# A change to a kernel

A Trainium2 kernel in Tile. Each change is traced through the code before it is run; then its result is given, and at the end why.

## The inputs

From the reference program:

~~~python
D_MODEL = 2048
BATCH = 1
SEQ = 256
DEPTH = 1
CONV_CH = D_MODEL
CONV_K = 3
N_HEADS = 16
N_KV_HEADS = 4
GROUP = N_HEADS // N_KV_HEADS
HEAD_DIM = 128
CMP_LEN = 32
CMP_STRIDE = 16
CMP_HIDDEN = 2 * HEAD_DIM
SLC_LEN = 64
SLC_TOPN = 16
WINDOW = 512
Q_BLOCK = 128
D_FF = 4 * D_MODEL
PLE_DIM = 256
REL_BUCKETS = 32
REL_EXACT = REL_BUCKETS // 2
REL_MAX_DIST = 4096
LN_EPS = 1e-5
NEG_INF = -1e30
FORCE_SCORE = 1e9
DN_ALPHA = (2 * DEPTH) ** 0.25
DN_BETA = (8 * DEPTH) ** -0.25
kernel_name = "hybrid_conv_nsa_gated_block"
_drawn_inputs = setup_inputs
def setup_inputs(seed: int = 0) -> dict:
    key = jax.random.key(seed)
    ks = jax.random.split(key, 24)
    f32 = jnp.float32
    n_in = sum(_in_sizes())
    kv_flat = CMP_LEN * HEAD_DIM
    def nrm(k, shape, scale):
        return jax.random.normal(k, shape, f32) * scale
    return {
        "x": nrm(ks[0], (BATCH, SEQ, D_MODEL), 1.0),
        "p": nrm(ks[1], (DEPTH, BATCH, SEQ, PLE_DIM), 1.0),
        "w_in": nrm(ks[2], (DEPTH, D_MODEL, n_in), D_MODEL ** -0.5),
        "conv_w": nrm(ks[3], (DEPTH, CONV_K, CONV_CH), CONV_K ** -0.5),
        "cmp_pe_k": nrm(ks[4], (DEPTH, CMP_LEN, HEAD_DIM), 0.1),
        "cmp_w1_k": nrm(ks[5], (DEPTH, kv_flat, CMP_HIDDEN), kv_flat ** -0.5),
        "cmp_w2_k": nrm(ks[6], (DEPTH, CMP_HIDDEN, HEAD_DIM), CMP_HIDDEN ** -0.5),
        "cmp_pe_v": nrm(ks[7], (DEPTH, CMP_LEN, HEAD_DIM), 0.1),
        "cmp_w1_v": nrm(ks[8], (DEPTH, kv_flat, CMP_HIDDEN), kv_flat ** -0.5),
        "cmp_w2_v": nrm(ks[9], (DEPTH, CMP_HIDDEN, HEAD_DIM), CMP_HIDDEN ** -0.5),
        "w_conv_out": nrm(ks[10], (DEPTH, CONV_CH, D_MODEL), CONV_CH ** -0.5),
        "w_attn_out": nrm(ks[11], (DEPTH, N_HEADS * HEAD_DIM, D_MODEL), (N_HEADS * HEAD_DIM) ** -0.5),
        "w_mix_out": nrm(ks[12], (DEPTH, D_MODEL, D_MODEL), DN_BETA * D_MODEL ** -0.5),
        "ln1_g": 1.0 + nrm(ks[13], (DEPTH, D_MODEL), 0.02),
        "ln1_b": nrm(ks[14], (DEPTH, D_MODEL), 0.02),
        "w_mlp_up": nrm(ks[15], (DEPTH, D_MODEL, D_FF), D_MODEL ** -0.5),
        "w_mlp_down": nrm(ks[16], (DEPTH, D_FF, D_MODEL), DN_BETA * D_FF ** -0.5),
        "w_ple": nrm(ks[17], (DEPTH, PLE_DIM, D_MODEL), DN_BETA * PLE_DIM ** -0.5),
        "w_ple_gate": nrm(ks[18], (DEPTH, D_MODEL, D_MODEL), D_MODEL ** -0.5),
        "ln2_g": 1.0 + nrm(ks[19], (DEPTH, D_MODEL), 0.02),
        "ln2_b": nrm(ks[20], (DEPTH, D_MODEL), 0.02),
        "rel_bias": nrm(ks[21], (REL_BUCKETS, N_HEADS), 0.5),
    }
def setup_inputs(seed=0):
    import zlib
    import numpy as np
    out = dict(_drawn_inputs(seed))
    spreads = {}
    factors = {'cmp_pe_k': 8.0,
     'cmp_w1_k': 3.63,
     'cmp_w2_k': 3.706,
     'cmp_pe_v': 7.024,
     'ln1_g': 2.72,
     'ln1_b': 2.735,
     'ln2_g': 2.912,
     'ln2_b': 2.87,
     'rel_bias': 2.74}
    for name, (base, spread) in spreads.items():
        noise = np.random.default_rng([zlib.crc32(name.encode()), seed]).standard_normal(out[name].shape)
        drawn = base * np.exp(spread * noise) if base else spread * noise
        out[name] = __import__('jax').numpy.asarray(drawn.astype(out[name].dtype))
    for name, factor in factors.items():
        out[name] = (out[name] * factor).astype(out[name].dtype)
    return out
~~~

## The kernel

This version passes the check below. Parts that the changes do not touch are left out, as marked.

~~~python
from contextlib import ExitStack, nullcontext
import numpy as np
import concourse.bass as bass
import concourse.tile as tile
from concourse import mybir
from concourse._compat import with_exitstack
from concourse.masks import make_identity
F32 = mybir.dt.float32
F32R = mybir.dt.float32r
AF = mybir.ActivationFunctionType
ALU = mybir.AluOpType
AX = mybir.AxisListType
P = 128
T = 256
NT = T // P
D = 2048
KT = D // P
DFF = 4 * D
NH, NKV, HD = 16, 4, 128
CMP_LEN, CMP_STRIDE = 32, 16
NCMP = (T - CMP_LEN) // CMP_STRIDE + 1
HID = 2 * HD
NB = 32
PLE = 256
LN_EPS = 1e-5
NEG = -1e30
ALPHA = 2.0 ** 0.25
SCALE = HD ** -0.5
GELU_C = 0.7978845608028654
LOG_STARTS = (16, 23, 32, 46, 64, 91, 128, 182)
C_BG, C_CG, C_HX, C_Q = 0, D, 2 * D, 3 * D
C_KC, C_VC, C_KS, C_VS, C_KW, C_VW = (4 * D + 512 * i for i in range(6))
C_NG = 4 * D + 512 * 6
C_MA = C_NG + 3 * NH
C_MB = C_MA + D
@with_exitstack
def block_kernel(ctx: ExitStack, tc: tile.TileContext, x, p, w_in, conv_w, cmp_pe_k, cmp_w1_k, cmp_w2_k,
# ... lines 38 to 40 left out
    x, p, w_in, conv_w, w_conv_out, w_attn_out, w_mix_out, w_mlp_up, w_mlp_down, w_ple, w_ple_gate, out = (
        a[0] for a in (x, p, w_in, conv_w, w_conv_out, w_attn_out, w_mix_out, w_mlp_up, w_mlp_down, w_ple,
                       w_ple_gate, out))
    p = p[0]
    const = ctx.enter_context(tc.tile_pool(name="const", bufs=1))
    big = ctx.enter_context(tc.tile_pool(name="big", bufs=1))
    wp = ctx.enter_context(tc.tile_pool(name="wp", bufs=1))
    dram = ctx.enter_context(tc.tile_pool(name="dram", bufs=1, space=bass.MemoryType.DRAM))
    psum = ctx.enter_context(tc.tile_pool(name="psum", bufs=1, space=bass.MemoryType.PSUM))
    def f32(ap):
        return ap.bitcast(F32)
    def after(ins):
        return tc.issue_after(ins) if ins is not None else nullcontext()
    def split(src, hi, lo):
        last_hi[0] = nc.scalar.activation(hi, src, AF.Copy).ins
        last_lo[0] = nc.vector.tensor_sub(lo, src, f32(hi)).ins
        return last_lo[0]
    last_hi, last_lo, last_whi, last_wlo, last_raw = [None], [None], [None], [None], [None]
    def on_rows(src):
        return src.rearrange("(k p) n -> p k n", p=P)
    def wchunk(src, nk, n, behind=None):
        raw = wp.tile([P, nk, n], F32, tag="raw", name="raw", bufs=4)
        last_raw[0] = nc.sync.dma_start(raw, src).ins
        hi = wp.tile([P, nk, n], F32R, tag="whi", name="whi", bufs=4)
        lo = wp.tile([P, nk, n], F32R, tag="wlo", name="wlo", bufs=3)
        low, high = behind if isinstance(behind, tuple) else (behind, None)
        with after(high):
            last_whi[0] = nc.scalar.activation(hi, raw, AF.Copy).ins
        with after(low):
            last_wlo[0] = nc.vector.tensor_sub(lo, raw, f32(hi)).ins
        return hi, lo
    def wstat(src, c0, mov, evac, r0=0, nk=4, ahead=None, behind=None, ps=None):
        apart = ps is not None
        if not apart:
            ps = [mm([P, 2, T]) for _ in range(2)]
        for k0 in range(0, KT, nk):
            hi, lo = wchunk(on_rows(src[r0 + k0 * P:r0 + (k0 + nk) * P, c0:c0 + 256]), nk, 256,
                            behind(k0 // nk) if behind is not None else None)
            if ahead is not None:
                for kk in range(nk):
                    ahead(k0 + kk)
            def high(kk, f):
                last_mm[0] = nc.tensor.matmul(
                    ps[f].rearrange("p a t -> p (a t)"), hi[:, kk, f * P:(f + 1) * P],
                    mov[:, k0 + kk].rearrange("p a t -> p (a t)"), start=(k0 + kk == 0),
                    stop=(k0 + kk == KT - 1), skip_group_check=True).ins
            def low(kk, f):
                last_mm[0] = nc.tensor.matmul(ps[f][:, 1, :], lo[:, kk, f * P:(f + 1) * P],
                                              mov[:, k0 + kk, 0, :], start=False, stop=False,
                                              skip_group_check=True).ins
            last = k0 + nk == KT
            parts_ = (low, high) if last and ahead is None or ahead is None and k0 // nk % 2 == 1 else (high, low)
            if apart:
                order = [(part, kk, f) for part in parts_ for f in range(2) for kk in range(nk)]
                if last:
                    order.sort(key=lambda o: o[2])
            else:
                order = [(part, kk, f) for part in parts_ for kk in range(nk) for f in range(2)]
            for part, kk, f in order:
                part(kk, f)
            yield
        for f in range(2 if evac is not None else 0):
            evac(f, ps[f][:, 0, :], ps[f][:, 1, :])
    def xstat(src, c0, n, sta, evac, r0=0, nkt=KT, ahead=None, behind=None, ps=None, kt0=0):
        if ps is None:
            ps = [mm([P, n]) for _ in range(NT)]
        for k2 in range(nkt // 2):
            hi, lo = wchunk(on_rows(src[r0 + k2 * 256:r0 + (k2 + 1) * 256, c0:c0 + n]), 2, n,
                            behind(k2) if behind is not None else None)
            for kk in range(2):
# ... lines 111 to 113 left out
                for t in range(NT):
                    ts = slice(t * P, (t + 1) * P)
                    nc.tensor.matmul(ps[t], sta[:, kt0 + kt, 0, ts], hi[:, kk, :], start=(kt == 0), stop=False)
                    nc.tensor.matmul(ps[t], sta[:, kt0 + kt, 1, ts], hi[:, kk, :], start=False, stop=False)
                for t in range(NT):
                    ts = slice(t * P, (t + 1) * P)
                    last_mm[0] = nc.tensor.matmul(ps[t], sta[:, kt0 + kt, 0, ts], lo[:, kk, :], start=False,
                                                  stop=(kt == nkt - 1)).ins
            yield
        for t in range(NT):
            evac(t, ps[t])
    last_mm = [None]
    shared = []
    turns_of = {"mm": 0, "sc": 0}
    def psum_tile(shape, kind):
        at = {"mm": (0, 1, 2, 3), "sc": (4, 5), "tp": (6,), "po": (7,)}[kind]
        n = turns_of.get(kind, 0)
        turns_of[kind] = n + 1
        return psum.tile(shape, F32, tag=f"b{at[n % len(at)]}", name=kind)
    def mm(shape):
        if not shared:
            return psum_tile(shape, "mm")
        shared.append(None)
        return bank((len(shared) - 2) % 4)
    def bank(i):
        return psum.tile([P, 512], F32, tag=f"b{(2, 3, 0, 1, 4, 5, 6, 7)[i]}", name="s")
    def run(*gens):
        for g in gens:
            for _ in g:
                pass
    def chain(*gens):
        for g in gens:
            yield from g
    def weave(main, places, side):
        done = 0
        for at, _ in enumerate(main):
            while done < len(places) and places[done] <= at:
                next(side, None)
                done += 1
        run(side)
    def evenly(n_side, n_main):
        return [i * n_main // n_side for i in range(n_side)]
    ident = const.tile([P, P], F32, name="ident")
    make_identity(nc, ident)
    NV = (3 + 2) * KT
    vecT = const.tile([P, NV], F32, name="vecT")
    gate = const.tile([P, NT, 3 * NH], F32, name="gate")
    mhalf = const.tile([P, 1], F32, name="mhalf")
    nc.gpsimd.memset(mhalf, -0.5)
    mhalf1 = const.tile([P, 1], F32, name="mhalf1")
    X = big.tile([P, KT, 2, T], F32R, tag="X", name="xT")
    O1 = big.tile([P, 2, 8 * T], F32, tag="O", name="O1")
    craw = O1[:, 0].rearrange("p (i h t) -> p i h t", i=2, h=NKV)
    turns = ("tp", "sc", "po", "sc")
    def transposed(nat, kt, behind=None):
        if shared:
            tp = bank(5 + kt // 2 % 3).rearrange("p (k t) -> p k t", k=2)
        else:
            tp = psum_tile([P, 2, T], turns[kt // 2 % len(turns)])
        with after(behind):
            for k in range(2):
                for t in range(NT):
                    nc.tensor.transpose(tp[:, k, t * P:(t + 1) * P], nat[:, t, (kt + k) * P:(kt + k + 1) * P],
                                        ident)
        return tp
    def add_to(dst):
        def evac(f, a, b):
            nc.scalar.activation(dst[:, f, :], a, AF.Copy)
            nc.vector.tensor_add(dst[:, f, :], dst[:, f, :], b)
        return evac
    def split_to(pool, put):
        def evac(f, a, b):
            m = pool.tile([P, T], F32, tag="ev", name="ev")
            nc.scalar.activation(m, a, AF.Copy)
            nc.vector.tensor_add(m, m, b)
            split(m, *put(f))
        return evac
    def back(a, first, *dims):
        return bass.AP(tensor=a.tensor, offset=a.offset + first, ap=[list(a.ap[0])] + [list(d) for d in dims])
    att = ctx.enter_context(ExitStack())
    ap = att.enter_context(tc.tile_pool(name="att", bufs=2))
    KN = 4 * P + 16
    AT = {(0, 1): 0, (0, 0): P, (1, 0): 2 * P, (2, 0): 3 * P, (1, 1): 3 * P + 16}
    kT = ap.tile([P, NKV, 2, KN], F32R, name="kT", bufs=1)
    vn = ap.tile([P, 2, NT, 2, 512], F32R, name="vn", bufs=1)
    vst = ap.tile([P, NKV, 2, HD], F32R, name="vst", bufs=1)
    rm = ap.tile([P, 4], F32, name="rm", bufs=1)
    pc = ap.tile([P, NT, 2, 4, 16], F32R, name="pc", bufs=1)
    rd = dram.tile([NH, 384], F32, name="rd")
    with tc.tile_pool(name="front", bufs=1) as fp:
        xnat = big.tile([P, NT, D], F32, tag="B", name="xnat")
        def x_load(kt):
            nc.sync.dma_start(xnat[:, :, kt * P:(kt + 2) * P],
                              x[:, kt * P:(kt + 2) * P].rearrange("(t p) d -> p t d", p=P))
        x_split = []
        def x_turn(kt):
            tp = transposed(xnat, kt, last_mm[0])
            low = split(tp, X[:, kt:kt + 2, 0, :], X[:, kt:kt + 2, 1, :])
            x_split.append((low, last_hi[0]))
        def x_ahead(kt):
            if kt % 2 == 0 and kt + 2 < KT:
                x_load(kt + 2)
                x_turn(kt + 2)
        warm = fp.tile([P, 1], F32, name="warm")
        nc.scalar.activation(warm, mhalf, AF.Copy)
        x_load(0)
        idle = X[:, KT - 1].rearrange("p a t -> p (a t)")
        nc.vector.memset(f32(idle), 0.0)
        for _ in range(3):
            pw = psum_tile([P, 512], "po")
            last_mm[0] = nc.tensor.matmul(pw, idle[:, :P], idle, start=True, stop=True).ins
        x_turn(0)
        run(wstat(w_in, C_KC, X, add_to(craw[:, 0, 0:2]), nk=2, ahead=x_ahead, behind=lambda k: x_split[k]))
        vecs = fp.tile([NV, P], F32, name="vecs")
        nc.gpsimd.dma_start(vecs[:3 * KT, :], conv_w.rearrange("k (c p) -> (k c) p", p=P))
        nc.gpsimd.dma_start(vecs[3 * KT:4 * KT, :], ln1_g.rearrange("o (c p) -> (o c) p", p=P))
        nc.gpsimd.dma_start(vecs[4 * KT:, :], ln1_b.rearrange("o (c p) -> (o c) p", p=P))
        tp = psum_tile([P, NV], "tp")
        with after(last_mm[0]):
            nc.tensor.transpose(tp, vecs, ident[:NV, :NV])
        nc.vector.tensor_copy(vecT, tp)
        tab = fp.tile([NB + 1, NH], F32, name="tab")
        nc.vector.memset(tab, NEG)
        nc.gpsimd.dma_start(tab[:NB, :], rel_bias)
        oh = ap.tile([NB + 1, 384], F32, tag="s1", name="oh")
        nc.gpsimd.dma_start(oh, onehot)
        nc.gpsimd.dma_start(rm, rowmask)
        pr = psum_tile([NH, 384], "sc")
        with after(last_mm[0]):
            nc.tensor.matmul(pr, tab, oh, start=True, stop=True)
        rv = ap.tile([NH, 384], F32, tag="s1", name="rv")
        nc.scalar.activation(rv, pr, AF.Copy)
        nc.gpsimd.dma_start(rd, rv)
        pn = fp.tile([CMP_LEN, 2, HD], F32, name="pn")
        peT = fp.tile([P, 2, CMP_LEN], F32, name="peT")
        tp = psum_tile([P, 2, CMP_LEN], "tp")
        for i, pe in enumerate((cmp_pe_k, cmp_pe_v)):
            nc.gpsimd.dma_start(pn[:, i, :], pe[0])
            with after(last_mm[0]):
                nc.tensor.transpose(tp[:, i, :], pn[:, i, :], ident[:CMP_LEN, :CMP_LEN])
        nc.vector.tensor_copy(peT, tp)
        run(wstat(w_in, C_KC + 256, X, add_to(craw[:, 0, 2:4])))
        nb = NKV * NCMP
        blk = big.tile([P, 2, CMP_LEN, 2, NKV * NCMP], F32R, tag="B", name="blk")
        craw_v = [wstat(w_in, C_VC + 256 * h, X, add_to(craw[:, 1, 2 * h:2 * h + 2])) for h in range(2)]
        def blocks(i):
            r = craw[:, i]
            bk = O1[:, 1, :CMP_LEN * nb].rearrange("p (l h c) -> p l h c", l=CMP_LEN, h=NKV)
            for h in range(NKV):
                view = bass.AP(tensor=r.tensor, offset=r.offset + T * h,
                               ap=[list(r.ap[0]), [1, CMP_LEN], [CMP_STRIDE, NCMP]])
                with after(last_wlo[0]):
                    nc.vector.tensor_tensor(bk[:, :, h, :], view,
                                            peT[:, i, :, None].to_broadcast([P, CMP_LEN, NCMP]), op=ALU.add)
                hs_ = slice(h * NCMP, (h + 1) * NCMP)
                split(bk[:, :, h, :], blk[:, i, :, 0, hs_], blk[:, i, :, 1, hs_])
                yield
        def compress(i, w1, w2):
            w2s = fp.tile([P, 2, HD], F32, tag="w2s", name="w2s")
            nc.gpsimd.dma_start(w2s, w2[0].rearrange("(e p) d -> p e d", p=P))
            ph = psum_tile([2 * nb, HID], "po")
            for l4 in range(CMP_LEN // 4):
                hi, lo = wchunk(on_rows(w1[0][l4 * 512:(l4 + 1) * 512, :]), 4, HID)
                for part in (hi, lo):
                    for k in range(4):
                        l = 4 * l4 + k
                        nc.tensor.matmul(ph, blk[:, i, l].rearrange("p a n -> p (a n)"), part[:, k, :],
                                         start=(part is hi and l == 0), stop=(part is lo and l == CMP_LEN - 1))
                if i == 0 and l4 >= 4:
                    next(blocks_v)
                yield
            hs = fp.tile([2 * nb, HID], F32, tag="hs", name="hs")
            nc.scalar.activation(hs, ph, AF.Copy)
            yield
            tp = psum_tile([P, 2, 2, 64], "tp")
            for e in range(2):
                nc.tensor.transpose(tp[:, e].rearrange("p a n -> p (a n)")[:, :2 * nb],
                                    hs[:, e * P:(e + 1) * P], ident[:2 * nb, :2 * nb])
            both = tp.rearrange("p e a n -> p e (a n)")
            g0 = fp.tile([P, 2, nb], F32, tag="g0", name="g0")
            g1 = fp.tile([P, 2, nb], F32, tag="g1", name="g1")
# ... lines 295 to 302 left out
            if i == 0:
                yield
                pk = psum_tile([P, NKV, NCMP], "po")
                for e in range(2):
                    nc.tensor.matmul(pk.rearrange("p h c -> p (h c)"), w2s[:, e, :], g0[:, e, :],
                                     start=(e == 0), stop=(e == 1))
                c0 = AT[2, 0]
                nc.vector.memset(f32(kT[:, :, :, c0 + NCMP:c0 + 16]), 0.0)
                split(pk, kT[:, :, 0, c0:c0 + NCMP], kT[:, :, 1, c0:c0 + NCMP])
            else:
                hx = fp.tile([P, 2, NKV, 8, 16], F32, name="hx")
# ... lines 314 to 320 left out
                yield
                pv = psum_tile([P, NKV, HD], "po")
                for h in range(NKV):
                    for e in range(2):
                        nc.tensor.matmul(pv[:, h, :], hx[:, e, h].rearrange("p g c -> p (g c)"),
                                         w2s[:, e, :], start=(e == 0), stop=(e == 1))
                vh, vl = vst[:, :, 0, :], vst[:, :, 1, :]
                split(pv, vh, vl)
                low0 = fp.tile([P, NKV, HD], F32, name="low0")
                nc.vector.tensor_scalar(low0, f32(vl), rm[:, 1:2], None, op0=ALU.mult)
                nc.vector.tensor_scalar(vl, f32(vl), rm[:, 3:4], None, op0=ALU.mult)
                for v, c, low in ((vl, 2, f32(vl)), (vh, 0, low0)):
                    nc.vector.scalar_tensor_tensor(v, f32(vh), rm[:, c:c + 1], low, op0=ALU.mult, op1=ALU.add)
            yield
        def v_window(lo_cols):
            def evac(t, ps):
                if lo_cols:
                    split(ps, vn[:, 1, t, 0, :280], vn[:, 1, t, 1, :280])
                else:
                    split(ps[:, :232], vn[:, 1, t, 0, 280:], vn[:, 1, t, 1, 280:])
                    nc.scalar.activation(gate[:, t, :], ps[:, 232:], AF.Sigmoid)
            return evac
        def keys(i, h):
            def evac(f, a, b):
                m = ap.tile([P, T], F32, tag="ev", name="ev")
                nc.scalar.activation(m, a, AF.Copy)
                nc.vector.tensor_add(m, m, b)
                k = kT[:, 2 * h + f]
                first, step = AT[i, 0], AT[i, 1] - AT[i, 0]
                split(m.rearrange("p (k t) -> p k t", k=2),
                      *(back(k, n * KN + first, (step, 2), (1, P)) for n in range(2)))
            return evac
        proj = [wstat(w_in, c0 + 256 * h, X, keys(i, h)) for i, c0 in enumerate((C_KS, C_KW)) for h in range(2)]
        proj += [xstat(w_in, C_VS, 512, X, lambda t, ps: split(ps, vn[:, 0, t, 0, :], vn[:, 0, t, 1, :])),
                 xstat(w_in, C_VW, 280, X, v_window(True)), xstat(w_in, C_VW + 280, 280, X, v_window(False))]
        blocks_v = blocks(1)
        weave(chain(*craw_v), (2, 3, 4, 5), blocks(0))
        weave(chain(*proj), evenly(8, 12) + [12, 13] + [12 + k for k in evenly(8, 12)] + [25, 27],
              chain(compress(0, cmp_w1_k, cmp_w2_k), compress(1, cmp_w1_v, cmp_w2_v)))
    o = big.tile([P, NH, T], F32, tag="O", name="o")
    aT = big.tile([P, KT, 2, T], F32R, tag="B", name="aT")
    def q_block(j, q):
        def put(h):
            return split_to(ap, lambda f: (q[:, 2 * h + f, 0, :], q[:, 2 * h + f, 1, :]))
        return [wstat(w_in, C_Q + j * 512 + 256 * h, X, put(h)) for h in range(2)]
    def conv_block(cp, c):
        cg = cp.tile([P, 2, T], F32, tag="cg", name="cg")
        z = cp.tile([P, 2, T + 2], F32, tag="z", name="z")
        cv = cp.tile([P, 2, T], F32, tag="cv", name="cv")
        def ev_hx(f, a, b):
            nc.vector.memset(z[:, f, 0:2], 0.0)
            nc.scalar.activation(z[:, f, 2:], a, AF.Copy)
            nc.vector.tensor_add(z[:, f, 2:], z[:, f, 2:], b)
            nc.vector.tensor_mul(z[:, f, 2:], z[:, f, 2:], cg[:, f, :])
            w = c + f
            nc.vector.tensor_scalar(cv[:, f, :], z[:, f, 0:T], vecT[:, w:w + 1], None, op0=ALU.mult)
            for k in (1, 2):
                nc.vector.scalar_tensor_tensor(cv[:, f, :], z[:, f, k:k + T], vecT[:, k * KT + w:k * KT + w + 1],
                                               cv[:, f, :], op0=ALU.mult, op1=ALU.add)
        def ev_bg(f, a, b):
            nc.scalar.activation(cg[:, f, :], a, AF.Copy)
            nc.vector.tensor_add(cg[:, f, :], cg[:, f, :], b)
            nc.vector.tensor_mul(cv[:, f, :], cv[:, f, :], cg[:, f, :])
            split(cv[:, f, :], aT[:, c + f, 0, :], aT[:, c + f, 1, :])
# ... lines 385 to 387 left out
    def attend(j, q):
        bias = ap.tile([P, 4, T], F32, tag="bias", name="bias", bufs=1)
        nc.scalar.dma_start(bias, bass.AP(tensor=rd.tensor, offset=rd.offset + 4 * j * 384,
                                          ap=[[1, P], [384, 4], [1, T]]))
        cb = ap.tile([P, NT, 4, 16], F32, tag="cb", name="cb", bufs=1)
# ... lines 393 to 396 left out
        cs = [ap.tile([P, NT, 2, 16], F32, tag="cs", name="cs") for _ in range(2)]
        def scores(g):
            hh = 4 * j + g
            s_all[g] = []
            for t in range(NT):
                s = ap.tile([P, 2, t + 1, P], F32, tag=f"s{t}", name="s")
                m = ap.tile([P, 6], F32, name="m", bufs=4)
# ... lines 404 to 437 left out
        def compressed(pair):
            s, h0 = cs[pair], 12 * j + 6 * pair
            st = ap.tile([P, 2, NT, 2], F32, tag="cst", name="cst", bufs=1)
# ... lines 441 to 453 left out
        def compressed_turn():
            tp = psum_tile([P, NT, P], "tp")
            for t in range(NT):
                nc.tensor.transpose(tp[:, t, :], f32(pc[:, t]).rearrange("p g n c -> p (g n c)"), ident)
            pcT = ap.tile([P, NT, P], F32R, tag="pcT", name="pcT", bufs=1)
            nc.scalar.activation(pcT, tp, AF.Copy)
            return pcT
        def turn(s, t, pT, g):
            tp = psum_tile([P, 2, t + 1, P], "tp")
            for b in range(2):
                for k in range(t + 1):
                    nc.tensor.transpose(tp[:, b, k, :], s[:, b, 1 - k if t and b == 0 else k], ident)
            split(tp, pT[:, 0, :, t:2 * t + 1, g, :], pT[:, 1, :, t:2 * t + 1, g, :])
        def values(pair, pT, pcT):
            po = psum_tile([P, NT, 2, P], "po")
# ... lines 469 to 486 left out
        for g in range(4):
# ... lines 488 to 490 left out
            if g % 2 == 0:
                pT = ap.tile([P, 2, 2, 3, 2, P], F32R, tag="pT", name="pT", bufs=1)
# ... lines 493 to 501 left out
    with tc.tile_pool(name="conv", bufs=1) as cp:
        q = ap.tile([P, 4, 2, T], F32R, tag="q", name="q", bufs=1)
        run(*q_block(0, q))
        for j in range(4):
            dense = conv_block(cp, 4 * j) + conv_block(cp, 4 * j + 2)
            if j < 3:
                nxt = ap.tile([P, 4, 2, T], F32R, tag="q", name="q", bufs=1)
# ... lines 509 to 513 left out
    post = ctx.enter_context(tc.tile_pool(name="post", bufs=2))
    post.tile([P, 320], F32, tag="gap", name="gap", bufs=1)
    late = ctx.enter_context(tc.tile_pool(name="late", bufs=1))
    ya = post.tile([P, NT, D], F32, tag="Y", name="ya", bufs=1)
    def sums_to(m, dst):
        sa = post.tile([P, 4, P], F32, tag="pn", name="sa", bufs=1)
        step = m.ap[1][0]
        nc.vector.tensor_sub(sa[:, 0:2, :], back(m, P, (-P, 2), (1, P)), back(m, step + P, (-step, 2), (1, P)))
        nc.vector.tensor_sub(sa[:, 2, :], sa[:, 0, :], m[:, 0, :P])
        nc.vector.tensor_add(sa[:, 3, :], sa[:, 2, :], m[:, 1, :P])
        split(sa, dst[:, :, 0, :], dst[:, :, 1, :])
    class Seven:
        def __init__(self, rows, c0, mat, raw, t, forms, b, t0, n=8, p0=0):
            self.rows, self.c0, self.mat, self.raw, self.t, self.forms, self.b, self.t0, self.n, self.p0 = (
                rows, c0, mat, raw, t, forms, b, t0, n, p0)
            self.raws, self.ts, self.sums, self.acc, self.onto, self.first = {}, {}, {}, {}, {}, p0
        def load(self, p):
            self.raws[p] = self.raw(p)
            with after(last_raw[0]):
                nc.sync.dma_start(self.raws[p], self.rows[:, p, :, self.c0:self.c0 + 1024])
        def b_forms(self, p):
            b = self.forms[:, self.b(p):self.b(p) + 4]
            split(back(self.raws[p], 0, (1536, 2), (1, 512)), b[:, 0:2], b[:, 2:4])
        def t_sums(self, p):
            r = self.raws[p]
            t13, t24 = (self.ts.setdefault(p, self.t(p)))[:2]
            nc.vector.tensor_tensor(t13, back(r, 0, (1536, 2), (1, 512)),
                                    r[:, 0, None, 512:].to_broadcast([P, 2, 512]), op=ALU.add)
            nc.vector.tensor_add(t24[:, 0], t13[:, 1], r[:, 0, :512])
            nc.vector.tensor_add(t24[:, 1], t24[:, 0], r[:, 1, :512])
        def t_forms(self, p):
            i, t = self.t0, self.ts[p]
            if len(t) == 3:
                split(t[2], self.forms[:, i:i + 4], self.forms[:, i + 4:i + 8])
            else:
                for i, t in zip((i, i + 2), t):
                    split(t, self.forms[:, i:i + 2], self.forms[:, i + 4:i + 6])
# ... lines 551 to 567 left out
        def second(self, own):
            for q in range(self.p0, self.n, 2):
                ps = self.onto.get(2) or (self.acc[1] if own is None else own)
                nk = min(2, self.n - q)
                hi, lo = wchunk(self.rows[:, q:q + nk, 1, self.c0:self.c0 + 512], nk, 512)
                for k in range(nk):
                    for i, (a, w) in enumerate(((0, hi), (1, hi), (0, lo))):
                        last_mm[0] = nc.tensor.matmul(ps, self.mat[:, 2 * (q + k) + 1, a, 0:P], w[:, k, :],
                                                      start=(own is not None and q + k == 0 and i == 0),
                                                      stop=(q + k == self.n - 1 and i == 2),
                                                      skip_group_check=own is None).ins
                yield
    def in_pairs(w):
        return w.rearrange("(q k p) n -> p q k n", k=2, p=P)
    def gate_seven(c_gate, raw):
        return Seven(in_pairs(w_in), c_gate + 1024, X, raw,
                     lambda p: [post.tile([P, 2, 512], F32, tag="m2", name="t") for _ in range(2)], None,
                     lambda p: 0, 4)
    def side(sv, tag):
        def x_sums(p):
            m = post.tile([P, 2, T], F32, tag=tag, name="m", bufs=1 if tag == "pT" else 2)
            nc.vector.tensor_add(m, f32(sv.mat[:, 2 * p:2 * p + 2, 0, :]), f32(sv.mat[:, 2 * p:2 * p + 2, 1, :]))
            sv.sums[p] = sv.forms[:, 12 + p % 2 * 2:14 + p % 2 * 2].rearrange("p a (c b t) -> p (a c) b t", c=2, b=2)
            sums_to(m, sv.sums[p])
# ... lines 592 to 611 left out
    def branch(c_gate, w, sta, sv, g, put, after_seven, last_two, close_at, meanwhile=lambda: iter(())):
        sg = {}
        def gate_block(j):
            sg[j] = post.tile([P, NT, 512], F32, tag="sg", name="sg")
            return xstat(w_in, c_gate + j * 512, 512, X,
                         lambda t, ps: nc.scalar.activation(sg[j][:, t, :], ps, AF.Sigmoid), ps=[bank(0), bank(1)])
        def out_block(j, banks, ahead=None):
            return xstat(w, j * 512, 512, sta, lambda t, ps: put(j, t, ps, sg[j][:, t, :]), ps=banks, ahead=ahead)
        sevens = side(sv, "pT")
# ... lines 621 to 626 left out
        u = [post.tile([P, 2, 512], F32, tag="m2", name="u") for _ in range(2)]
# ... lines 628 to 651 left out
    def put_a(j, t, ps, sg):
        nc.vector.tensor_mul(ya[:, t, j * 512:(j + 1) * 512], ps, sg)
    seven_a = gate_seven(C_MA, lambda p: late.tile([P, 2, 1024], F32, tag="rs", name="rs", bufs=1))
    seven_a.forms = post.tile([P, 16, 512], F32R, tag="C", name="forms", bufs=1)
# ... lines 656 to 658 left out
    def o_split():
        oT.append(post.tile([P, KT, 2, T], F32R, tag="C", name="oT", bufs=1))
    def o_turn(j, sg):
        def ahead(kt):
            k = kt // 4 if j == 2 else kt // 2
            if (kt % 4 == 0 if j == 2 else kt % 2 == 0) and k < 4:
                c = 2 * k + 8 * (j - 2)
                with after(last_whi[0]), after(last_wlo[0]):
                    split(o[:, c:c + 2, :], oT[0][:, c:c + 2, 0, :], oT[0][:, c:c + 2, 1, :])
        return ahead
    seven_b = gate_seven(C_MB, lambda p: tr[-1][:, p % 2])
    tr = []
    def next_load():
        tr.append(big.tile([P, 2, 2, 1024], F32, tag="O", name="tr"))
        seven_b.load(0)
        yield
    branch(C_MA, w_conv_out, aT, seven_a, ya[:, :, 1024:], put_a, o_split, o_turn, (0, 2, 3, 5, 6), next_load)
    seven_b.forms = big.tile([P, 16, 512], F32R, tag="B", name="forms")
    g_mix = late.tile([P, NT, 1024], F32, tag="rs", name="g", bufs=1)
    mixes = []
    def put_mix(j, t, ps, sg):
        nc.vector.tensor_mul(sg, ps, sg)
        nc.vector.tensor_add(sg, sg, ya[:, t, j * 512:(j + 1) * 512])
    def mix_tile():
        mixes.append(big.tile([P, KT, 2, T], F32R, tag="B", name="mix"))
    def mix_turn(todo):
        def ahead(kt):
            if kt in todo:
                j, nat, k = todo[kt]
                k0 = 4 * j + k
                tp = transposed(nat, k)
                split(tp, mixes[0][:, k0:k0 + 2, 0, :], mixes[0][:, k0:k0 + 2, 1, :])
        return ahead
    def mix_turns(j, sg):
        if j == 2:
            return mix_turn({6: (0, sg[0], 0), 8: (0, sg[0], 2), 10: (1, sg[1], 0), 12: (1, sg[1], 2)})
        return mix_turn({4: (2, sg[2], 0), 8: (2, sg[2], 2)})
    sg = branch(C_MB, w_attn_out, oT[0], seven_b, g_mix, put_mix, mix_tile, mix_turns, (0, 2, 3, 5, 6))
    mix = mixes[0]
    xres = post.tile([P, NT, D], F32, tag="C", name="xres", bufs=1)
    pn = post.tile([P, NT, PLE], F32, name="pn", bufs=1)
    nc.scalar.dma_start(pn, p.rearrange("(t p) d -> p t d", p=P))
    pT = post.tile([P, 2, 2, T], F32R, name="pT", bufs=1)
    tp = transposed(pn, 0)
    split(tp, pT[:, :, 0, :], pT[:, :, 1, :])
    y = post.tile([P, NT, D], F32, tag="Y", name="y", bufs=1)
    stats = post.tile([P, NT, 4, 6], F32, tag="st", name="stats", bufs=1)
    def moments(t, stats):
        mv = post.tile([P, 2], F32, tag="mv", name="mv")
        nc.vector.bn_aggr(mv, stats[:, t].rearrange("p a b -> p (a b)"))
        r = post.tile([P, 1], F32, tag="r", name="r")
        nc.vector.tensor_scalar(r, mv[:, 1:2], LN_EPS, None, op0=ALU.add)
        r2 = post.tile([P, 1], F32, tag="r2", name="r2")
        nc.gpsimd.tensor_tensor(r2, r, mhalf, op=ALU.pow)
        return mv[:, 0:1], r2
    sv_mix = Seven(in_pairs(w_mix_out), 0, mix, lambda p: tr[-1][:, p % 2],
                   lambda p: [post.tile([P, 2, 512], F32, tag="m2", name="t") for _ in range(2)],
                   big.tile([P, 16, 512], F32R, tag="X", name="forms"), lambda p: 0, 4, n=4)
    def mix_block(j, banks, k0=0, ahead=None):
        cs = slice(j * 512, (j + 1) * 512)
        def ev(t, ps):
            if k0:
                nc.vector.tensor_add(y[:, t, cs], y[:, t, cs], ps)
            else:
                nc.vector.scalar_tensor_tensor(y[:, t, cs], xres[:, t, cs], ALPHA, ps, op0=ALU.mult, op1=ALU.add)
            nc.vector.bn_stats(stats[:, t, j, :], y[:, t, cs])
        return xstat(w_mix_out, j * 512, 512, mix, ev, r0=k0 * P, nkt=KT - k0, ps=banks, ahead=ahead, kt0=k0)
    def x_again():
        for i in range(17):
            if i in (1, 5, 9, 13):
                cs = slice((2, 3, 0, 1)[i // 4] * 512, (2, 3, 0, 1)[i // 4] * 512 + 512)
                with after(last_raw[0]):
                    nc.sync.dma_start(xres[:, :, cs], x[:, cs].rearrange("(t p) d -> p t d", p=P))
            yield
    def mix_close():
        a = sv_mix.acc
        u = [post.tile([P, 2, 512], F32, tag="m2", name="u") for _ in range(2)]
# ... lines 736 to 740 left out
        for dst, v, w, op in ((y00, x00, a[1], ALU.add), (u2, u2, a[6], ALU.add), (u4, u2, a[5], ALU.subtract),
                              (y11, x11, a[5], ALU.add), (y01, x01, a[3], ALU.add), (u3, u2, a[7], ALU.add),
                              (y10, x10, a[4], ALU.add), (y01, y01, u4, ALU.subtract), (y10, y10, u3, ALU.add),
                              (y11, y11, u3, ALU.subtract)):
# ... lines 745 to 750 left out
        ps = bank(4)
        for i, _ in enumerate(sv_mix.second(ps)):
# ... lines 753 to 761 left out
    C = post.tile([P, 2, NT * D], F32, tag="C", name="ple_gb", bufs=1)
    ple = C[:, 0].rearrange("p (t d) -> p t d", t=NT)
    gb = C[:, 1].rearrange("p (t d) -> p t d", t=2)
    x1 = big.tile([P, KT, 2, T], F32R, tag="X", name="x1")
    mv1 = post.tile([P, NT, 2], F32, name="mv1", bufs=1)
    r1 = post.tile([P, 2, NT], F32, name="r1", bufs=1)
# ... lines 768 to 772 left out
    def x1_norm(j):
        cs = slice(j * 512, (j + 1) * 512)
        for t in range(NT):
            last = nc.vector.tensor_scalar(y[:, t, cs], y[:, t, cs], mom[t][0], mom[t][1],
                                           op0=ALU.subtract, op1=ALU.mult)
        return last.ins
    x1_lo = []
    def x1_turn(kt0):
        tp = transposed(y, kt0, last_mm[0])
        m = post.tile([P, 2, T], F32, tag="m2", name="m", bufs=2)
        for k in range(2):
            kt = kt0 + k
            g, b = vecT[:, 3 * KT + kt:3 * KT + kt + 1], vecT[:, 4 * KT + kt:4 * KT + kt + 1]
            with after(last_hi[0]):
                nc.scalar.activation(m[:, k, :], tp[:, k, :], AF.Identity, bias=b, scale=g)
        x1_lo.append(split(m, x1[:, kt0:kt0 + 2, 0, :], x1[:, kt0:kt0 + 2, 1, :]))
    def residual(i, j):
        cs = slice(j * 512, (j + 1) * 512)
        for t in range(NT):
            v = y[:, t, cs]
            with after(last_wlo[0]):
                if i == 2:
                    nc.vector.scalar_tensor_tensor(v, v, ALPHA, ple[:, t, cs], op0=ALU.mult, op1=ALU.add)
                else:
                    nc.vector.tensor_tensor(v, v, gb[:, i, cs], op=(ALU.mult, ALU.add)[i])
    def gb_load(dst, i, v):
        with after(last_wlo[0]):
            nc.vector.memset(dst[:, i, 0:1], 0.0)
        nc.gpsimd.dma_start(dst[:, i, :], v.to_broadcast([P, D]))
    def steps_of(*calls):
        for f, *args in calls:
            f(*args)
            yield
# ... lines 806 to 816 left out
    def x1_ahead(kt):
        if kt % 4 == 0 and kt + 8 < KT:
            with tc.issue_after(x1_lo[kt // 2]):
                x1_norm(kt // 4 + 2)
        if kt % 2 == 0 and kt + 6 < KT:
            x1_turn(kt + 6)
    for j in range(4):
        cs = slice(j * 512, (j + 1) * 512)
        def ev_gate(t, ps):
            sg = post.tile([P, 512], F32, tag="sg", name="sg")
            nc.scalar.activation(sg, ps, AF.Sigmoid)
            nc.vector.tensor_mul(ple[:, t, cs], sg, ple[:, t, cs])
# ... lines 829 to 837 left out
    stats2 = post.tile([P, NT, 4, 6], F32, tag="st", name="stats2", bufs=1)
    def finish(t, turned=()):
        mu, rs = moments(t, stats2)
        if turned:
            tp = bank(4)
            nc.tensor.transpose(tp[0:1, 0:P], mu, ident)
            row = post.tile([1, P], F32, name="row", bufs=1)
# ... lines 845 to 859 left out
    def up(c, p, banks):
        ps = [b.rearrange("p (a t) -> p a t", a=2) for b in banks]
        yield from wstat(w_mlp_up, c * 2048 + p * 256, x1, None, ps=ps)
        ab = post.tile([P, 2, 2, T], F32, tag="m2", name="ab", bufs=2)
# ... lines 864 to 870 left out
        if p < sv.n:
            if p == 5 and c < 3:
                sv.sums[p] = post.tile([P, 4, 2, P], F32R, tag="pT", name="sums", bufs=1)
            else:
                sv.sums[p] = post.tile([P, 4, 2, P], F32R, tag="sg", name="sums")
            sums_to(m, sv.sums[p])
    def down(c, j, banks, nkt=KT):
        cs = slice(j * 512, (j + 1) * 512)
        def ev(t, ps):
            nc.vector.tensor_add(y[:, t, cs], y[:, t, cs], ps)
            if c == 3:
                nc.vector.bn_stats(stats2[:, t, j, :], y[:, t, cs])
        k0 = sv.n * 2 % KT if j < 2 else 0
        return xstat(w_mlp_down, j * 512, 512, h, ev if nkt == KT else lambda t, ps: None, r0=c * 2048 + k0 * P,
                     nkt=nkt - k0, ps=banks, kt0=k0), ev
    def up_banks(c, p):
        a, b = (0, 1) if p > 1 else ((0, 1), (6, 7))[p] if c == 0 else ((0, 3), (1, 2))[p]
        return [bank(a), bank(b)]
    for c in range(4):
        h = big.tile([P, KT, 2, T], F32R, tag="B", name="h")
        forms = post.tile([P, 16, 512], F32R, tag="C", name="forms", bufs=1)
        tr = big.tile([P, 8, 512], F32, tag="O", name="tr")
        tf = tr[:, 0:4]
        def raw(p):
            if p % 2 == 0:
                return late.tile([P, 2, 1024], F32, tag="rs", name="rs", bufs=1)
            return tr[:, 4:8].rearrange("p (k a) n -> p k (a n)", k=2)
# ... lines 898 to 901 left out
        def quarters(c0):
            return [y[:, t, a:a + 512] for t in range(2) for a in (c0, c0 + 512)]
        def close(a, u, y00, y01, y10, y11):
            u2, u3, u4 = u
            nc.scalar.activation(u2, a[1], AF.Copy)
            for out_, v, w, op in ((y00, y00, a[1], ALU.add), (y01, y01, a[3], ALU.add),
                                   (u2, u2, a[6], ALU.add), (u4, u2, a[5], ALU.subtract),
                                   (u3, u2, a[7], ALU.add), (y11, y11, a[5], ALU.add),
                                   (y10, y10, a[4], ALU.add), (y01, y01, u4, ALU.subtract),
                                   (y10, y10, u3, ALU.add), (y11, y11, u3, ALU.subtract)):
                with after(last_wlo[0]):
                    nc.vector.tensor_tensor(out_, v, w, op=op)
# ... lines 914 to 933 left out
        for i in range(5):
# ... lines 935 to 945 left out
            if i == 3:
                u = [post.tile([P, 2, 512], F32, tag="m2", name="u", bufs=2) for _ in range(2)]
# ... lines 948 to 952 left out
        ps = bank(4)
# ... lines 954 to 980 left out
    wh = big.tile([P, KT, 512], F32R, tag="X", name="wh")
    wl = []
    def last_weights():
        raws = []
        def load(k):
            rows = on_rows(w_mlp_down[(3 * KT + k) * P:(3 * KT + k + (4 if k == 0 else 2)) * P, 3 * 512:])
            if k == 0:
                two = late.tile([P, 4, 512], F32, tag="rs", name="rawl", bufs=1)
                raws.extend((two[:, 0:2], two[:, 2:4]))
                raw = two
            else:
                raws.append(post.tile([P, 2, 512], F32, tag="pT", name="rawl", bufs=1) if k == 4 else
                            post.tile([P, 2, 512], F32, tag="sg", name="rawl") if k in (6, 8) else
                            wp.tile([P, 2, 512], F32, tag="raw", name="rawl", bufs=4))
                raw = raws[-1]
            last_raw[0] = nc.sync.dma_start(raw, rows).ins
# ... lines 997 to 1009 left out
    for i in range(8):
        if i == 3:
            sv.products(7, (1, 3, 5, 7, 6, 4))
            wl.append(post.tile([P, KT, 512], F32R, tag="C", name="wl", bufs=1))
# ... lines 1014 to 1016 left out
        if i == 2:
            gb2 = big.tile([P, 2, D], F32, tag="O", name="gb2")
            gb_load(gb2, 0, ln2_g)
            gb_load(gb2, 1, ln2_b)
        if i == 3:
            u = [post.tile([P, 2, 512], F32, tag="m2", name="u", bufs=2) for _ in range(2)]
# ... lines 1023 to 1026 left out
    def block_stats(j, t):
        with after(last_wlo[0]):
            nc.vector.bn_stats(stats2[:, t, j, :], y[:, t, j * 512:(j + 1) * 512])
    ps = bank(4)
# ... lines 1031 to 1041 left out
    yg = post.tile([P, 2, 512], F32, tag="m2", name="yg")
    for t in range(NT):
        ts = slice(t * P, (t + 1) * P)
        ps = bank(6 + t)
        for kt in range(KT):
# ... lines 1047 to 1062 left out
def _onehot():
    e = np.zeros((NB + 1, 384), np.float32)
    for i in range(383):
        d = i - 127
        if d < 0:
            e[NB, i] = 1.0
        elif d < 16:
            e[d, i] = 1.0
        else:
            e[15 + sum(d >= s for s in LOG_STARTS), i] = 1.0
    e[NB, 383] = 1.0
    return e
def _rowmask():
    e = np.zeros((2, 4, 16, 4), np.float32)
    for g in range(2):
        e[g, 0, :, 2 * g] = e[g, 2, :, 2 * g] = e[g, 1, :, 2 * g + 1] = 1.0
    return e.reshape(P, 4)
_INS = ['x', 'p', 'w_in', 'conv_w', 'cmp_pe_k', 'cmp_w1_k', 'cmp_w2_k', 'cmp_pe_v', 'cmp_w1_v', 'cmp_w2_v',
        'w_conv_out', 'w_attn_out', 'w_mix_out', 'ln1_g', 'ln1_b', 'w_mlp_up', 'w_mlp_down', 'w_ple',
        'w_ple_gate', 'ln2_g', 'ln2_b', 'rel_bias']
_OUTS = [((1, 256, 2048), 'float32')]
def kernel(**inputs):
# ... lines 1085 to 1093 left out
    for name, a in given.items():
        arrays[f"in_{name}_dram"] = a
        args.append(nc.dram_tensor(f"in_{name}_dram", a.shape, _mybir.dt.from_np(a.dtype), kind="ExternalInput").ap())
    for i, (shape, dtype) in enumerate(_OUTS):
        dt = _mybir.dt.from_np(np.dtype(dtype))
        args.append(nc.dram_tensor(f"out_{i}_dram", shape, dt, kind="ExternalOutput").ap())
# ... lines 1100 to 1105 left out
~~~

## The check

Each version is built for the chip and then run in the instruction-level simulator with its race detector on. The run must end, and the outputs must be finite and agree with the reference within bounds. A version can fail by a data race, a semaphore race, a deadlock, NaN or inf, wrong values, a read of memory that it has not written, or a refusal by the build. The simulator fills memory that was never written with NaN and refuses most reads of bytes that still belong to an earlier tile. Tile gives a tile its slot at its first write; tiles of one tag take their slots in the order in which the code first writes them, while other ready work may be reordered; a deadlock over slots is found when the kernel is built. The race detector takes semaphore waits and drains, with what follows from them, as order. Queue order serves between TensorE's matmuls and transposes, except in the row-tile case below; on another engine it does not order a compute instruction's write after an earlier compute instruction's read, whatever the distance. It also counts as data races, when nothing orders them, two engines on one PSUM bank and 32-partition quadrant, reads included; two matmuls from different row tiles of one tiling mode into one bank and quadrant; and two Pool instructions in which different Q7 cores both read or both write the same 16 partitions, the cores being counted from each operand's start partition. A wait on an engine's compute instruction covers its earlier compute instructions. Most reads of SBUF or PSUM bytes last written under another tensor's name are refused, padding included.

## Change 1, to the kernel above

~~~diff
--- before.py
+++ after.py
@@ -203,41 +203,99 @@
     with tc.tile_pool(name="front", bufs=1) as fp:
         xnat = big.tile([P, NT, D], F32, tag="B", name="xnat")
         def x_load(kt):
-            nc.sync.dma_start(xnat[:, :, kt * P:(kt + 2) * P],
-                              x[:, kt * P:(kt + 2) * P].rearrange("(t p) d -> p t d", p=P))
+            with after(last_raw[0]):
+                last_raw[0] = nc.sync.dma_start(xnat[:, :, kt * P:(kt + 2) * P],
+                                                x[:, kt * P:(kt + 2) * P].rearrange("(t p) d -> p t d", p=P)).ins
         x_split = []
-        def x_turn(kt):
+        def x_turn(kt, apart):
             tp = transposed(xnat, kt, last_mm[0])
-            low = split(tp, X[:, kt:kt + 2, 0, :], X[:, kt:kt + 2, 1, :])
-            x_split.append((low, last_hi[0]))
-        def x_ahead(kt):
-            if kt % 2 == 0 and kt + 2 < KT:
-                x_load(kt + 2)
-                x_turn(kt + 2)
+            if apart:
+                for k in range(2):
+                    with after(last_lo[0]):
+                        low = split(tp[:, k], X[:, kt + k, 0, :], X[:, kt + k, 1, :])
+                    x_split.append((low, last_hi[0]))
+            else:
+                low = split(tp, X[:, kt:kt + 2, 0, :], X[:, kt:kt + 2, 1, :])
+                x_split.extend([(low, last_hi[0])] * 2)
         warm = fp.tile([P, 1], F32, name="warm")
         nc.scalar.activation(warm, mhalf, AF.Copy)
         x_load(0)
         idle = X[:, KT - 1].rearrange("p a t -> p (a t)")
         nc.vector.memset(f32(idle), 0.0)
-        for _ in range(3):
-            pw = psum_tile([P, 512], "po")
-            last_mm[0] = nc.tensor.matmul(pw, idle[:, :P], idle, start=True, stop=True).ins
-        x_turn(0)
-        run(wstat(w_in, C_KC, X, add_to(craw[:, 0, 0:2]), nk=2, ahead=x_ahead, behind=lambda k: x_split[k]))
+        def idles(n, cols):
+            for _ in range(n):
+                pw = psum_tile([P, 512], "po")
+                with after(last_mm[0]):
+                    last_mm[0] = nc.tensor.matmul(pw[:, :cols], idle[:, :P], idle[:, :cols], start=True, stop=True).ins
+        def on_sync(dst, src):
+            with after(last_raw[0]):
+                last_raw[0] = nc.sync.dma_start(dst, src).ins
+        def piece(k0, nk):
+            raw = wp.tile([P, nk, 512], F32, tag="raw", name="raw", bufs=4)
+            on_sync(raw, on_rows(w_in[k0 * P:(k0 + nk) * P, C_KC:C_KC + 512]))
+            return raw
+        sizes = [1] * 6 + [2] * 5
+        starts = [sum(sizes[:i]) for i in range(len(sizes))]
+        raws = {i: piece(starts[i], 1) for i in range(2)}
+        x_load(2)
+        raws.update({i: piece(starts[i], 1) for i in (2, 3)})
+        x_load(4)
+        idles(3, 512)
+        x_turn(0, True)
+        idles(2, 256)
+        ps = [mm([P, 2, T]) for _ in range(4)]
+        for i, (k0, nk) in enumerate(zip(starts, sizes)):
+            raw = raws.pop(i, None)
+            if raw is None:
+                raw = piece(k0, nk)
+            if k0 >= 4 and (k0 + nk) % 2 == 0 and k0 + nk < KT:
+                x_load(k0 + nk)
+            hi = wp.tile([P, nk, 512], F32R, tag="whi", name="whi", bufs=4)
+            lo = wp.tile([P, nk, 512], F32R, tag="wlo", name="wlo", bufs=3)
+            low, high = x_split[k0]
+            with after(high):
+                last_whi[0] = nc.scalar.activation(hi, raw, AF.Copy).ins
+            with after(low):
+                last_wlo[0] = nc.vector.tensor_sub(lo, raw, f32(hi)).ins
+            steps = [(part, kk, f) for part in (0, 1) for kk in range(nk) for f in range(4)]
+            if k0 + nk == KT:
+                steps.sort(key=lambda o: o[2])
+            for n, (part, kk, f) in enumerate(steps):
+                if n == 4 * nk and nk == 2 and k0 + 2 < KT:
+                    x_turn(k0 + 2, False)
+                w, mov = (lo, X[:, k0 + kk, 0]) if part else (hi, X[:, k0 + kk].rearrange("p a t -> p (a t)"))
+                with after(last_mm[0]):
+                    last_mm[0] = nc.tensor.matmul(
+                        ps[f][:, 1, :] if part else ps[f].rearrange("p a t -> p (a t)"), w[:, kk, f * P:(f + 1) * P],
+                        mov, start=(k0 + kk == 0 and not part), stop=(k0 + kk == KT - 1 and part == 1),
+                        skip_group_check=True).ins
+            if nk == 1 and k0 % 2 == 0:
+                x_turn(k0 + 2, k0 == 0)
+            if i == 3:
+                held = last_wlo[0]
+        keep = add_to(craw[:, 0])
+        for f in range(4):
+            keep(f, ps[f][:, 0, :], ps[f][:, 1, :])
+        last_pool = [None]
+        def on_pool(dst, src):
+            with after(last_pool[0]):
+                last_pool[0] = nc.gpsimd.dma_start(dst, src).ins
         vecs = fp.tile([NV, P], F32, name="vecs")
-        nc.gpsimd.dma_start(vecs[:3 * KT, :], conv_w.rearrange("k (c p) -> (k c) p", p=P))
-        nc.gpsimd.dma_start(vecs[3 * KT:4 * KT, :], ln1_g.rearrange("o (c p) -> (o c) p", p=P))
-        nc.gpsimd.dma_start(vecs[4 * KT:, :], ln1_b.rearrange("o (c p) -> (o c) p", p=P))
+        with after(held):
+            nc.vector.memset(vecs[:, 0:1], 0.0)
+        on_pool(vecs[:3 * KT, :], conv_w.rearrange("k (c p) -> (k c) p", p=P))
+        on_pool(vecs[3 * KT:4 * KT, :], ln1_g.rearrange("o (c p) -> (o c) p", p=P))
+        on_pool(vecs[4 * KT:, :], ln1_b.rearrange("o (c p) -> (o c) p", p=P))
         tp = psum_tile([P, NV], "tp")
         with after(last_mm[0]):
             nc.tensor.transpose(tp, vecs, ident[:NV, :NV])
         nc.vector.tensor_copy(vecT, tp)
         tab = fp.tile([NB + 1, NH], F32, name="tab")
         nc.vector.memset(tab, NEG)
-        nc.gpsimd.dma_start(tab[:NB, :], rel_bias)
+        on_pool(tab[:NB, :], rel_bias)
         oh = ap.tile([NB + 1, 384], F32, tag="s1", name="oh")
-        nc.gpsimd.dma_start(oh, onehot)
-        nc.gpsimd.dma_start(rm, rowmask)
+        on_pool(oh, onehot)
+        on_pool(rm, rowmask)
         pr = psum_tile([NH, 384], "sc")
         with after(last_mm[0]):
             nc.tensor.matmul(pr, tab, oh, start=True, stop=True)
@@ -248,11 +306,10 @@
         peT = fp.tile([P, 2, CMP_LEN], F32, name="peT")
         tp = psum_tile([P, 2, CMP_LEN], "tp")
         for i, pe in enumerate((cmp_pe_k, cmp_pe_v)):
-            nc.gpsimd.dma_start(pn[:, i, :], pe[0])
+            on_pool(pn[:, i, :], pe[0])
             with after(last_mm[0]):
                 nc.tensor.transpose(tp[:, i, :], pn[:, i, :], ident[:CMP_LEN, :CMP_LEN])
         nc.vector.tensor_copy(peT, tp)
-        run(wstat(w_in, C_KC + 256, X, add_to(craw[:, 0, 2:4])))
         nb = NKV * NCMP
         blk = big.tile([P, 2, CMP_LEN, 2, NKV * NCMP], F32R, tag="B", name="blk")
         craw_v = [wstat(w_in, C_VC + 256 * h, X, add_to(craw[:, 1, 2 * h:2 * h + 2])) for h in range(2)]
@@ -270,7 +327,7 @@
                 yield
         def compress(i, w1, w2):
             w2s = fp.tile([P, 2, HD], F32, tag="w2s", name="w2s")
-            nc.gpsimd.dma_start(w2s, w2[0].rearrange("(e p) d -> p e d", p=P))
+            on_pool(w2s, w2[0].rearrange("(e p) d -> p e d", p=P))
             ph = psum_tile([2 * nb, HID], "po")
             for l4 in range(CMP_LEN // 4):
                 hi, lo = wchunk(on_rows(w1[0][l4 * 512:(l4 + 1) * 512, :]), 4, HID)
~~~

### Trace

1. Hunk by hunk.
 - `x_load` now hangs on `last_raw[0]` and records itself there. It writes `xnat` (tag `B`), two 128-column groups per call.
 - `x_turn(kt, apart)` either splits per column group or as a pair, and puts two entries in `x_split`. It uses banks b4 to b7 through `transposed`.
 - `x_ahead` and the `wstat` call for `C_KC` are removed. An inline loop over `sizes` replaces them, with `piece` tiles of tag `raw`, plus `whi` and `wlo`, and four `mm` banks.
 - `idles` issues 3 + 2 dummy matmuls on b7.
 - `add_to(craw[:, 0])` now covers four heads, and the second `wstat` (`C_KC + 256`) is removed.
 - `on_pool` chains the small Pool DMAs, and a memset of `vecs[:, 0:1]` after `held` is added.

2. Pool tag sizes. A `piece` with nk = 2 takes 2·512·4 = 4096 bytes per partition. The old `wchunk` with nk = 4, n = 256 takes 4·256·4 = 4096 as well, and `whi`/`wlo` follow the same count. No tag grows, so there is no space question.

3. PSUM banks. `ps = [mm([P, 2, T]) for _ in range(4)]`: 2·256·4 = 2048 bytes each, one bank per tile, turns 0 to 3, so b0, b1, b2, b3. Previously two calls of two tiles also advanced `turns_of["mm"]` by 4, so later turns keep their parity. The transposes use b6, b4/b5 and b7, apart from these. The idles use b7 as does `x_turn(4)`, and the tile tag serializes them by release.

4. Accumulation. Is a bank's `start` issued once? `start=(k0 + kk == 0 and not part)` is true for i = 0, part 0, each f, over the whole 512 columns of bank f. The Trainium skill's PSUM page says that this clears the bits of that bank and that later matmuls without it add. The low part adds into `ps[f][:, 1, :]` afterwards. For the last chunk, `steps.sort(key=lambda o: o[2])` is stable, so within each f the high part precedes the low part, and `stop` falls on the low part. Each bank gets the hi·(hi,lo) and lo·hi terms. This closes.

5. Indices of the chunks. `sizes = [1] * 6 + [2] * 5` sums to 16, and `starts` is 0, 1, 2, 3, 4, 5, 6, 8, 10, 12, 14. Four pieces are taken ahead (0 to 3), which fill the four `raw` slots; piece 4 waits for the release of piece 0, whose readers come earlier in the code. No slot cycle follows.

6. `x_split[k0]`: is the entry present? `x_turn(0, True)` appends two, for 0 and 1. At i = 0 the tail calls `x_turn(2, True)`, entries 2 and 3. At i = 2 it calls `x_turn(4, False)`, entries 4 and 5. At i = 4 it calls `x_turn(6, False)`, entries 6 and 7. At i = 6, in the middle of the steps (n == 8), `x_turn(8, False)` follows. Every `x_split[k0]` exists when it is read.

7. Who writes the columns of `xnat` before each transposing read? The loads before the loop are `x_load(0)`, `x_load(2)` and `x_load(4)`, which cover groups 0 to 5. Inside the loop the condition is `if k0 >= 4 and (k0 + nk) % 2 == 0 and k0 + nk < KT`.
 - i = 4: k0 = 4, nk = 1, sum 5, odd, so no load.
 - i = 5: k0 = 5, nk = 1, sum 6, so `x_load(6)`.
 - i = 6: k0 = 6, nk = 2, sum 8, so `x_load(8)`, ahead of `x_turn(8)` in the same trip.
 - i = 9: k0 = 12, sum 14, so `x_load(14)`, ahead of `x_turn(14)`.
 - i = 10: sum 16, no load, and no turn since `k0 + 2 < KT` fails.

8. The same trips for the turns: `if nk == 1 and k0 % 2 == 0: x_turn(k0 + 2, k0 == 0)`. Trip i = 4 calls `x_turn(6, False)` at its end. `transposed(xnat, 6, ...)` reads `nat[:, t, (kt + k) * P:(kt + k + 1) * P]`, columns 768 to 1023 for both t. The only load of those columns is `x_load(6)` at i = 5, one trip later in the code.

9. Could the scheduler put the load first? Dependencies follow the order of the code: the transposes read, and the later DMA writes the same columns, which is a write after a read, so the load waits for the transposes. The load also hangs behind `last_raw[0]`, by then the piece of i = 5. No order lets the load precede the read.

10. What do those bytes hold? `xnat` is the first tile of tag `B` in `big`, and columns 768 to 1023 have no other writer: the memset goes to `idle`, in `X`. They were never written, so they hold the NaN fill. The transposes read them, and `split` would put the result into `X[:, 6:8]`, which every projection uses. The read itself is the first thing met.

11. Remaining places. `idle` is `X[:, 15]`, memset before the dummies and overwritten by `x_turn(14)`, later in code, so ordered. `vecs[:, 0:1]` is memset by Vector over 80 partitions and the three DMAs then cover rows 0:48, 48:64 and 64:80, all of it. `held` is set at i == 3. The first `after(last_lo[0])` in `x_turn(0, True)` meets `None` and becomes `nullcontext()`. `on_pool` is defined before `compress` runs. `craw[:, 0]` as `dst` gives `dst[:, f, :]` for f in 0..3, all four heads. These close.

12. Weighing: step 8 holds on every schedule, early in the run, ahead of any output. No build refusal or slot cycle was found that would precede it. The NaN values would be a consequence; the read of never-written `xnat` columns comes first. The forecast is a failure by that read.

Verdict before the run: it reads memory that it has not written, or goes out of bounds (chance of passing: 4 in 100).

### Result

The version produced NaN or inf.

~~~text
NonfiniteError: sc_209 has 65536 nan elements, 100%
~~~

## Trying a fix

Steps 8 and 10 found it; it surfaced as NaN, not a refused read. `sc_209` fits `x_turn(6, False)`'s "sc" tile: 128·2·256 = 65536 elements, all from unloaded columns. The repair must put `x_load(6)` into trip i = 4, ahead of that turn.

~~~diff
--- before.py
+++ after.py
@@ -249,6 +249,6 @@
             if raw is None:
                 raw = piece(k0, nk)
-            if k0 >= 4 and (k0 + nk) % 2 == 0 and k0 + nk < KT:
-                x_load(k0 + nk)
+            if k0 >= 4 and k0 % 2 == 0 and k0 + 2 < KT:
+                x_load(k0 + 2)
             hi = wp.tile([P, nk, 512], F32R, tag="whi", name="whi", bufs=4)
             lo = wp.tile([P, nk, 512], F32R, tag="wlo", name="wlo", bufs=3)
~~~

Trips with `k0` 4, 6, 8, 10 and 12 now load groups 6, 8, 10, 12 and 14, each before its turn in the same trip; the two-group trips keep their loads. The count of DMAs and all tiles stay the same. The load of group 6 follows piece 4 in the sync chain, whose slot needs only trip 0, so no cycle appears. A second fault hidden by the NaN is the remaining risk. Chance of passing: 88 in 100.

The patched version passed the check.

The run confirms that with group 6 loaded in the trip that turns it the check passes, and no second fault showed behind the NaN; the patched version was not run on a chip. The patch cures the fault: the transposes now read columns that a DMA wrote. Trip i = 4 is not the only place that the repair could use: a load of group 6 earlier in the code, or its turn in trip i = 5 after the load there, would also put the load before the read. Nothing of the change is given up. The load of group 6 only moves ahead of piece 5 in the sync chain, and the later loads keep their trips.

## Why change 1 failed

The rule comes from the code and the check's stated NaN fill: columns of `xnat` must be loaded, in code order, before `transposed` reads them; a load written later becomes a write after the read. In the earlier kernel `x_ahead` protected this by calling `x_load(kt + 2)` immediately before `x_turn(kt + 2)`.

By the code a chip would be harmed too: it would transpose stale SBUF into `X[:, 6:8]`, finite or not (not run).

The trace in hindsight. Steps 7 and 8 decided it, and step 9 rightly shows that no schedule rescues it.

Steps 10 and 12 are false on what is met first: "The read itself is the first thing met" and "the read of never-written `xnat` columns comes first". Unwritten memory holds NaN, the read was let through, and the run stopped at the non-finite result of the transposes.

The patched version keeps the chunk sizes, banks, `x_split` order and Pool chain that steps 2 to 6 and 11 closed, and it passed, so the result supports those closings in the simulator.

To carry over. When a loop with uniform steps becomes one with mixed chunk sizes, list for each trip the group loaded and the group consumed, especially at the trip where the size changes, and check that each load precedes its consumer in code order.
